# A change to a kernel

A Trainium2 kernel in Tile. Each change is traced through the code before it is run; then its result is given, and at the end why.

## The inputs

From the reference program:

~~~python
D_MODEL = 1024
BATCH = 1
SEQ = 1024
DEPTH = 1
GRID_W = 64
CTX_LEN = 256
N_HEADS = 8
HEAD_DIM = 64
ATTN_W = N_HEADS * HEAD_DIM
WIN_ROWS_MAX = 8
WIN_COLS = 16
FOURIER_GROUPS = 4
FOURIER_GROUP_DIM = 64
FOURIER_W = FOURIER_GROUPS * FOURIER_GROUP_DIM
CONV_W = 256
CONV_K = 31
N_BRANCHES = 3
NORM_EPS = 1e-6
IN_SIZES = (ATTN_W,) * 4 + (FOURIER_W,) * 2 + (CONV_W,) * 3 + (D_MODEL,) * N_BRANCHES
IN_W = sum(IN_SIZES)
kernel_name = 'hybrid_natten_fourier_conformer_prefix_block'
_drawn_inputs = setup_inputs
def setup_inputs(seed: int = 0) -> dict:
    key = jax.random.key(seed)
    ks = jax.random.split(key, 20)
    def nrm(k, shape, s):
        return jax.random.normal(k, shape, jnp.float32) * s
    return {
        'x': nrm(ks[0], (BATCH, SEQ, D_MODEL), 1.0),
        'c': nrm(ks[1], (BATCH, D_MODEL), 1.0),
        'ctx': nrm(ks[2], (BATCH, CTX_LEN, D_MODEL), 1.0),
        'c_ctx': nrm(ks[3], (D_MODEL,), 1.0),
        'w_mod': nrm(ks[4], (DEPTH, D_MODEL, 3 * D_MODEL), 0.5 * D_MODEL ** -0.5),
        'b_mod': nrm(ks[5], (DEPTH, 3 * D_MODEL), 0.01),
        'g_pre': 1.0 + nrm(ks[6], (DEPTH, D_MODEL), 0.02),
        'g_post': 1.0 + nrm(ks[7], (DEPTH, D_MODEL), 0.02),
        'w_in': nrm(ks[8], (DEPTH, D_MODEL, IN_W), D_MODEL ** -0.5),
        'rpb': nrm(ks[9], (DEPTH, N_HEADS, 2 * WIN_ROWS_MAX - 1, 2 * WIN_COLS - 1), 0.5),
        'w_four': nrm(ks[10], (DEPTH, FOURIER_W, FOURIER_W), FOURIER_W ** -0.5),
        'conv_dw': nrm(ks[11], (DEPTH, CONV_K, CONV_W), CONV_K ** -0.5),
        'conv_db': nrm(ks[12], (DEPTH, CONV_W), 0.01),
        'conv_ln_g': 1.0 + nrm(ks[13], (DEPTH, CONV_W), 0.02),
        'conv_ln_b': nrm(ks[14], (DEPTH, CONV_W), 0.01),
        'w_pw': nrm(ks[15], (DEPTH, CONV_W, CONV_W), CONV_W ** -0.5),
        'p_attn': nrm(ks[16], (DEPTH, ATTN_W, D_MODEL), ATTN_W ** -0.5),
        'p_four': nrm(ks[17], (DEPTH, FOURIER_W, D_MODEL), FOURIER_W ** -0.5),
        'p_conv': nrm(ks[18], (DEPTH, CONV_W, D_MODEL), CONV_W ** -0.5),
        'w_out': nrm(ks[19], (DEPTH, D_MODEL, D_MODEL), D_MODEL ** -0.5),
    }
def setup_inputs(seed=0):
    import zlib
    import numpy as np
    out = dict(_drawn_inputs(seed))
    spreads = {}
    factors = {'b_mod': 5.172,
     'g_pre': 6.523,
     'g_post': 25.982,
     'rpb': 5.323,
     'conv_db': 50.985,
     'conv_ln_g': 39.654,
     'conv_ln_b': 64.0}
    for name, (base, spread) in spreads.items():
        noise = np.random.default_rng([zlib.crc32(name.encode()), seed]).standard_normal(out[name].shape)
        drawn = base * np.exp(spread * noise) if base else spread * noise
        out[name] = jnp.asarray(drawn.astype(out[name].dtype))
    for name, factor in factors.items():
        out[name] = (out[name] * factor).astype(out[name].dtype)
    return out
~~~

## The kernel

This version passes the check below. Parts that the changes do not touch are left out, as marked.

~~~python
import math
from contextlib import ExitStack
import numpy as np
import concourse.bass as bass
import concourse.tile as tile
from concourse import mybir
from concourse._compat import with_exitstack
from concourse.masks import make_identity
F32 = mybir.dt.float32
F32R = mybir.dt.float32r
BF16 = mybir.dt.bfloat16
AF = mybir.ActivationFunctionType
ALU = mybir.AluOpType
PSUM = bass.MemoryType.PSUM
DRAM = bass.MemoryType.DRAM
P = 128
D = 1024
T = 1024
TC = 256
KT = D // P
EPS = 1e-6
OFF = 1.0e30
BIG = 3.0e38
GW = 64
ROWS = T // GW
CONV_K = 31
PADL = CONV_K // 2
RPB_R0 = 5
RPB_ROWS = 26
RPB_PITCH = 32
# ... lines 31 to 44 stand in the diff
    def after(later, earlier):
        tc.add_manual_dep(later.ins, earlier.ins.name,
                          mybir.DependencyInfo(mybir.DependencyClass.NoSync, mybir.DependencyReason.DATA),
                          reason="issue order")
    def pools(stack, **kw):
        return stack.enter_context(tc.tile_pool(reuse_waits="tile", **kw))
    dpool = ctx.enter_context(tc.tile_pool(name="dpool", bufs=1, space=DRAM))
    vd = dpool.tile([T + TC, D], F32, name="vd")
    fcd = dpool.tile([8, P, T], F32, name="fcd")
    thd = dpool.tile([16, P, T], F32, name="thd")
    rsd = dpool.tile([1, T], F32, name="rsd")
    wsd = dpool.tile([8, P, 1024], F32, name="wsd")
    cst = ctx.enter_context(tc.tile_pool(name="cst", bufs=1))
    wp = ctx.enter_context(tc.tile_pool(name="wp", bufs=2))
    hstack = ctx.enter_context(ExitStack())
    hp = pools(hstack, name="hp", bufs=1)
    colt = cst.tile([P, NCOL], F32, name="colt")
    sp.dma_start(colt, cols)
    ident = cst.tile([P, P], F32, name="ident")
    make_identity(nc, ident)
    mhalf = cst.tile([P, 1], F32, name="mhalf")
    pool.memset(mhalf, -0.5)
    ones = cst.tile([P, P], F32, name="ones")
    pool.memset(ones, 1.0)
    hb = cst.tile([P, 4], F32, name="hb")
    dve.tensor_scalar(out=hb, in0=colt[:, COL_LG:COL_LG + 4], scalar1=0.5, scalar2=None, op0=ALU.mult)
    hh = [hp.tile([P, T], F32R, tag=f"hh{k}", name=f"hh{k}") for k in range(KT)]
    hl = [hp.tile([P, T], F32R, tag=f"hl{k}", name=f"hl{k}") for k in range(KT)]
    def split(src, hi, lo, lo_eng=None):
        return act.copy(hi, src), (lo_eng or pool).tensor_tensor(out=lo, in0=src, in1=f32(hi), op=ALU.subtract)
    wq = []
    held = []
    state = {"raw": 0, "spl": 0, "grain": 2}
    def wreq(ap, k, n, parts=1, lo=None):
        wq.append([ap, k, n, None, None, None, parts, lo])
        return len(wq) - 1
    def emit_raw(i):
        while state["raw"] <= min(i, len(wq) - 1):
            e = wq[state["raw"]]
            t = wp.tile([P, e[1], e[2]], F32, tag="raw", bufs=2, name=f"raw{state['raw']}")
            sp.dma_start(t, e[0])
            e[3] = t
            state["raw"] += 1
    def emit_split(i):
        while state["spl"] <= min(i, len(wq) - 1):
            j = state["spl"]
            emit_raw(j)
            e = wq[j]
            if e[6] == 0:
                state["spl"] += 1
# ... lines 95 to 103 stand in the diff
            state["spl"] += 1
    def wget(i):
        emit_split(i)
        emit_raw(i + 1)
        emit_split(i + 1)
        emit_raw(i + 2)
        return wq[i][4], wq[i][5]
    def wcol(c0, parts=1):
        return wreq(w_in[:, c0:c0 + P].rearrange("(k p) c -> p k c", p=P), KT, P, parts)
    def mm3(ps, wh, wl, mh, ml, start, stop, **kw):
        pe.matmul(ps, wh, mh, start=start, stop=False, **kw)
        pe.matmul(ps, wh, ml, start=False, stop=False, **kw)
        pe.matmul(ps, wl, mh, start=False, stop=stop, **kw)
    def tokens_half(pm, wh, wl, half):
        ps = pm.tile([P, 512], F32, tag="m", name="ps")
        s = slice(half * 512, half * 512 + 512)
        for k in range(KT):
            mm3(ps, wh[:, k], wl[:, k], hh[k][:, s], hl[k][:, s], k == 0, k == KT - 1)
            if (k + 1) % state["grain"] == 0 and k < KT - 1:
# ... lines 123 to 125 left out
        ps = None
# ... lines 127 to 135 left out
    i_s = [[0, 0, 0] for _ in range(8)]
# ... lines 137 to 140 left out
    for what in border:
# ... lines 142 to 144 left out
        elif what[0] == "k":
            i_kc[n] = wcol(K0 + n * P)
        elif what[0] == "d":
# ... lines 148 to 155 left out
    for what in sum(plan, []) + ["s1"]:
# ... lines 157 to 159 left out
        elif what[0] == "q":
            i_q[n] = wcol(Q0 + n * P, 2)
        elif what[0] == "g":
# ... lines 163 to 167 left out
    for kind, d, c0 in ([("s", 14, SF0 + 6 * P), ("s", 10, SF0 + 2 * P), ("s", 2, SC0 + 2 * P), ("s", 4, SC0 + 4 * P), ("s", 6, SC0 + 6 * P), ("g", 6, GC0), ("g", 4, GF0), ("g", 0, GA0)]
                        + [("a", d, SA0 + d * P) for d in range(0, 8, 2)]):
        pairs.append((kind, d, [wcol(c0 + i * P, 0) for i in range(2)]))
    for d in range(8):
        i_p[d] = wreq(pst[:, d * P:(d + 1) * P].rearrange("(k p) c -> p k c", p=P), KT, P)
    st = ExitStack()
    stm = ExitStack()
    p0 = pools(stm, name="p0", bufs=1)
    pz = pools(stm, name="pz", bufs=2)
    pst0 = pools(st, name="pst0", bufs=2, space=PSUM)
    ps0 = pools(st, name="ps0", bufs=1, space=PSUM)
    sman = ExitStack()
    sman.enter_context(tc.manual_schedule(engines={
        mybir.EngineType.PE, mybir.EngineType.Activation, mybir.EngineType.DVE, mybir.EngineType.Pool,
        mybir.EngineType.SP}))
# ... lines 183 to 221 stand in the diff
        return xt
    def norm_scale(xt, pl, jp, jtag, eng=None):
        jk = jp.tile([P, D], F32, tag=jtag, name="sq", bufs=1)
        ms = pl.tile([P, 1], F32, tag="ms", name="ms", bufs=3)
        if eng is dve:
            dve.tensor_tensor_reduce(out=jk, in0=xt, in1=xt, scale=1.0 / D, scalar=EPS, op0=ALU.mult,
                                     op1=ALU.add, accum_out=ms)
        else:
            ss = pl.tile([P, 1], F32, tag="ss", name="ss", bufs=3)
            act.activation(jk, xt, AF.Square, accum_out=ss)
            dve.tensor_scalar(out=ms, in0=ss, scalar1=1.0 / D, scalar2=EPS, op0=ALU.mult, op1=ALU.add)
        rs = pl.tile([P, 1], F32, tag="rs", name="rs", bufs=3)
# ... lines 234 to 251 stand in the diff
        tp = pst0.tile([P, 512], F32, tag="tp", name="tp")
# ... lines 253 to 264 stand in the diff
        t = h32s[k, h] = pz.tile([P, 512], F32, tag="h32", name="h32", bufs=3)
        src = xT[k][:, H[h]]
        if eng is act:
            act.activation(t, src, AF.Identity, scale=av[:, k:k + 1], bias=sv[:, k:k + 1])
        else:
            dve.tensor_scalar(out=t, in0=src, scalar1=av[:, k:k + 1], scalar2=sv[:, k:k + 1],
                              op0=ALU.mult, op1=ALU.add)
    def h_split(k, h, eng=None):
        split(h32s.pop((k, h)), hh[k][:, H[h]], hl[k][:, H[h]], eng)
    def h_part(k, h, eng=None, meng=act):
        h_mod(k, h, meng)
# ... lines 276 to 281 stand in the diff
                if lo:
                    pe.matmul(c_ps[c][h], wh[:, cs], hl[k][:, H[h]], start=False, stop=k == KT - 1)
# ... lines 284 to 392 stand in the diff
    cva = pools(sb, name="cva", bufs=1, side="right")
    gt = pools(sb, name="gt", bufs=2, side="right")
    su = ExitStack()
    cv = pools(su, name="cv", bufs=1, side="right")
    UE, UW = 529, 1060
    u = [cv.tile([P, UW], F32, name=f"u{c}") for c in range(2)]
    cacc = [cva.tile([P, T + 2], F32, name=f"cacc{c}") for c in range(2)]
    for c in range(2):
        pool.memset(u[c][:, 0:7], 0.0)
        pool.memset(u[c][:, 519:UE + 8], 0.0)
        pool.memset(u[c][:, UE + 520:], 0.0)
    def glu(c, h, ca, cb):
        th = gt.tile([P, 512], F32, tag="gth", name="th")
        act.activation(th, cb, AF.Tanh, scale=0.5)
        dst = u[c].rearrange("p (r x) -> p r x", r=2)[:, :, 7 + 256 * h:263 + 256 * h]
        th, ca = (v.rearrange("p (x r) -> p r x", r=2) for v in (th, ca))
        dve.scalar_tensor_tensor(out=dst, in0=th, scalar=1.0, in1=ca, op0=ALU.add, op1=ALU.mult)
    dwt = colt[:, COL_DW:COL_DW + 2 * CONV_K]
    dve.tensor_scalar(out=dwt, in0=dwt, scalar1=0.5, scalar2=None, op0=ALU.mult)
# ... lines 412 to 419 left out
    def fir(acc, src, ws, n, first=None):
        for k, w in enumerate(ws):
            v = src[:, k:k + n]
            if k > 0:
                tc.keep_in_program_order(dve.scalar_tensor_tensor(
                    out=acc, in0=v, scalar=w, in1=acc, op0=ALU.mult, op1=ALU.add))
            elif first is None:
                after(dve.tensor_scalar(out=acc, in0=v, scalar1=w, scalar2=None, op0=ALU.mult), ctx_scaled[-1])
            else:
                dve.scalar_tensor_tensor(out=acc, in0=v, scalar=w, in1=first, op0=ALU.mult, op1=ALU.subtract)
            yield
    def conv_gen(c):
        bias = colt[:, COL_DB + c:COL_DB + c + 1]
        uo, ue = u[c][:, 0:527], u[c][:, UE:UE + 528]
        pa, pb = cacc[c][:, 0:513], cacc[c][:, 514:]
        yield from fir(pa, ue, [wk(c, k) for k in range(0, CONV_K, 2)], 513)
        yield from fir(cb_, uo, [wk(c, k) for k in range(1, CONV_K, 2)], 512)
# ... lines 437 to 443 left out
    for h in range(2):
        glu(0, h, c_ps[0][h], c_ps[2][h])
    ca1 = [cv.tile([P, 512], F32, name=f"ca1{h}") for h in range(2)]
    for h in range(2):
        act.copy(ca1[h], c_ps[1][h])
# ... lines 449 to 453 left out
    def taps(n):
        for _ in range(n):
            next(conv, None)
    man = ctx.enter_context(ExitStack())
    man.enter_context(tc.manual_schedule(engines={mybir.EngineType.PE}))
    fx = ExitStack()
    kcp = pools(fx, name="kcp", bufs=1)
    kctx = [kcp.tile([P, 2, TC], F32R, name=f"kctx{p}") for p in range(4)]
    bx = ExitStack()
    hcp = pools(bx, name="hcp", bufs=1)
    ch_ = [hcp.tile([P, TC], F32R, name=f"ch{k}") for k in range(KT)]
    cl_ = [hcp.tile([P, TC], F32R, name=f"cl{k}") for k in range(KT)]
    yf = [hcp.tile([P, T], F32, name=f"yf{m}") for m in range(2)]
    fa = pools(bx, name="fa", bufs=1)
    uts = [fa.tile([P, T], F32, tag=f"fold{c}", name=f"ut{c}") for c in range(2)]
    bs = ExitStack()
# ... lines 470 to 473 left out
    def defer(n, f):
        if now[0] is None:
            f()
        else:
            later.append((now[0] + n, f))
    def put_k(dst, ps, s):
        for h_, (a, b) in enumerate(((0, 64), (64, 0))):
            act.activation(dst[a:a + 64, h_, s], ps[a:a + 64], AF.Copy, scale=-0.125)
            def low(h_=h_, a=a, b=b):
                dve.scalar_tensor_tensor(out=dst[b:b + 64, h_, s], in0=ps[a:a + 64], scalar=-0.125,
                                         in1=f32(dst[a:a + 64, h_, s]), op0=ALU.mult, op1=ALU.subtract)
            defer(1 + h_, low)
    def gate_tile(wi, pmx, tmp, pre, post):
        wh, wl = wget(wi)
        for h in range(2):
# ... lines 489 to 492 left out
            act.activation(th, ps, AF.Tanh, scale=0.5)
            s = slice(h * 512, h * 512 + 512)
            def gate(th=th, ps=ps, s=s):
                dve.scalar_tensor_tensor(out=th, in0=th, scalar=1.0, in1=ps, op0=ALU.add, op1=ALU.mult)
                pool.tensor_tensor(out=post(s), in0=pre(s), in1=th, op=ALU.mult)
# ... lines 498 to 507 left out
    def vtag():
        vcount.append(0)
        i = len(vcount) % 4
        return {"tag": "vs", "bufs": 2} if i < 2 else {"tag": ("e32", "o32")[i - 2], "bufs": 1}
    def value_part(ch, wi, tiles):
        wh, wl = wget(i_v[ch][wi])
        for t in range(10):
            for kk in range(4):
                k = 4 * wi + kk
                if t < 8:
                    lh, ll = hh[k][:, t * P:(t + 1) * P], hl[k][:, t * P:(t + 1) * P]
                else:
                    lh, ll = ch_[k][:, (t - 8) * P:(t - 7) * P], cl_[k][:, (t - 8) * P:(t - 7) * P]
                mm3(tiles[t // 2][:, t % 2], lh, ll, wh[:, kk], wl[:, kk], k == 0 and t % 2 == 0,
                    k == KT - 1, skip_group_check=True)
            yield
            if wi == 1 and t % 2 == 1:
                for i in range(2):
                    vs = hb2["p"].tile([P, 2, 4, 64], F32R, **vtag(), name="vs")
                    psv = tiles[t // 2][:, i].rearrange("p (a b c) -> p a b c", a=2, b=2)
                    act.copy(vs[:, :, 0:4:3], psv)
                    dve.tensor_tensor(out=vs[:, :, 1:3], in0=psv, in1=f32(vs[:, :, 0:4:3]), op=ALU.subtract)
                    sp.dma_start(vd[(t - 1 + i) * P:(t + i) * P, ch * 512:(ch + 1) * 512],
                                 f32(vs.rearrange("p a b c -> p (a b c)")))
    def context_keys(p):
        wh, wl = wget(i_kc[p])
        ps = pm.tile([P, 256], F32, tag="m", name="ps")
        for k in range(KT):
            mm3(ps, wh[:, k], wl[:, k], ch_[k], cl_[k], k == 0, k == KT - 1)
            if k == 3:
                yield
        put_k(kctx[p], ps, slice(0, TC))
        yield
    def dft_part(ch, i, eo):
        wh, wl = wget(i_dft[ch][i])
        eo.append(pm.tile([P, 2, 256], F32, tag="m", name="eo"))
        for m in range(2):
            ms = slice(m * P, (m + 1) * P)
# ... lines 546 to 550 left out
        for m in range(2):
# ... lines 552 to 557 left out
            if ch == 0:
                dve.tensor_tensor(out=yf[m][:, T - 1:T - 256:-1], in0=es[:, 1:], in1=pso[:, 1:], op=ALU.add)
            else:
                dve.tensor_tensor(out=yf[m][:, T - 256:T - 512:-1], in0=es, in1=pso, op=ALU.add)
                pool.tensor_copy(yf[m][:, 512:513], edge[m][:, 1:2])
    def put_th(row):
        def use(h, v):
            th = gt.tile([P, 512], F32, tag="gth", name="th")
            act.activation(th, v, AF.Tanh, scale=0.5)
            sp.dma_start(thd[row][:, h * 512:h * 512 + 512], th)
        return use
    hb2 = {}
    def main_b():
        for c in range(2):
            yield from col_tile(i_uf[c], lambda h, v: act.copy(uts[c][:, h * 512:h * 512 + 512], v))
        yield from col_tile(i_cb1, lambda h, v: glu(1, h, ca1[h], v))
        for what in border:
            n = int(what[1])
            if what[0] == "v":
                if what[2] == "0":
                    tiles = [pm.tile([P, 2, 256], F32, tag="m", name="ps") for _ in range(5)]
                yield from value_part(n, int(what[2]), tiles)
            elif what[0] == "k":
                yield from context_keys(n)
            elif what[0] == "d":
# ... lines 583 to 587 left out
        for m in range(2):
            sp.dma_start(fcd[4 + m], yf[m])
    main = main_b()
    tap = {"rate": 0, "acc": 0.0}
    def adv(n):
        for _ in range(n):
# ... lines 594 to 598 left out
    cxs = ExitStack()
    cx = pools(cxs, name="cx", bufs=1)
    cz = pools(cxs, name="cz", bufs=2)
    cts = [norm_load(ctxt, i, cx) for i in range(2)]
    ctx_scaled = [f() for f in [norm_scale(t, cx, cz, "junk") for t in cts]]
    adv(12)
    for k in range(KT):
        adv(1)
        tp = pt_.tile([P, 256], F32, tag="t", name="tp")
        for i in range(2):
            pe.transpose(tp[:, i * P:(i + 1) * P], cts[i][:, k * P:(k + 1) * P], ident)
        h32 = cz.tile([P, 256], F32, tag="h32", name="h32")
        act.activation(h32, tp, AF.Identity, scale=avc[:, k:k + 1], bias=svc[:, k:k + 1])
# ... lines 612 to 614 left out
    fs_ = ExitStack()
# ... lines 616 to 618 left out
    def half_load(src, shape, tag, bp, b2, rtag=None):
        r = b2.tile(shape, F32, tag=rtag or f"cr{tag}", name=f"r_{tag}", bufs=2 if rtag else 1)
        sp.dma_start(r, src)
        hi = bp.tile(shape, F32R, name=f"h_{tag}")
        lo = bp.tile(shape, F32R, name=f"l_{tag}")
        split(r, hi, lo)
        return hi, lo
# ... lines 626 to 628 left out
    ef, of, alt = [], [], []
    def fold(c):
# ... lines 631 to 633 left out
        rev = ut[:, T - 1:512:-1]
# ... lines 635 to 642 left out
        ef.append((eh, el))
        of.append((oh, ol))
    def fold_alt(c):
# ... lines 646 to 649 left out
        dve.tensor_tensor(out=df, in0=ut[:, 0:T:2], in1=ut[:, 1:T:2], op=ALU.subtract)
# ... lines 651 to 653 left out
        alt.append((ah, al))
# ... lines 655 to 659 left out
    for si, (bh_, bl_) in enumerate(((bch, bcl), (bsh, bsl))):
        for k in range(2):
# ... lines 662 to 664 left out
            lo = fa.tile([P, 256], F32R, name=f"wcl{si}{k}")
            split(ps, hi, lo, dve)
            wch[si][k] = (hi, lo)
# ... lines 668 to 684 left out
        ps = pt_.tile([P, 2], F32, tag="t", name="ps")
# ... lines 686 to 693 left out
    for _ in main:
# ... lines 695 to 733 left out
    def q_tile(p):
        wh, wl = wget(i_q[p])
        for h in range(2):
            qd = a1.tile([P, 2, 2, 4, P], F32R, tag="qd", name="qd", bufs=3)
            for v in tokens_half(pm, wh, wl, h):
# ... lines 739 to 741 left out
                def put(h_, a, b, v=v, qd=qd):
                    src = v[a:a + 64].rearrange("p (r j c) -> p j r c", r=8, j=4)
# ... lines 744 to 771 left out
    act.activation(omat, ones, AF.Copy, scale=1.0 / 256.0)
# ... lines 773 to 775 left out
    def split_ln(src):
        hi = b2.tile([P, 512], F32R, tag="lnh", name="hi", bufs=4)
        lo = b2.tile([P, 512], F32R, tag="lnl", name="lo", bufs=4)
# ... lines 779 to 786 left out
    for h, s in enumerate(halves):
# ... lines 788 to 792 left out
        for c in range(2):
            dve.tensor_tensor(out=cacc[c][:, s], in0=cacc[c][:, s], in1=mean, op=ALU.subtract)
            tq.append(b2.tile([P, 512], F32, tag="lnq", name="t"))
# ... lines 796 to 799 left out
        pv_ = psc.tile([P, 4, 2], F32, tag="sc", name="pv_")
# ... lines 801 to 833 left out
    for _ in main:
# ... lines 835 to 871 left out
    live = {}
# ... lines 873 to 877 left out
    WIN = (lambda n: 0, lambda n: TC)
    CTX = (lambda n: n, lambda n: 0)
# ... lines 880 to 908 left out
    def exps(p, a, j, h_):
# ... lines 910 to 912 left out
        sc = scf[:, 512 - n:512 + TC] if h_ == 0 else scf[:, 512 + TC:1024 + n]
# ... lines 914 to 919 left out
        act.activation(pr, pr, AF.Exp, scale=-1.0, bias=mn, accum_out=sums)
# ... lines 921 to 928 left out
    def turn(p, a, j, h_):
        n, kw = 12 * WJ[j], 4 * WJ[j]
        pr, _ = live.pop(("pr", p, a, j, h_))
        tp = ppt.tile([P, 8, P], F32, tag="tp", name="tp")
        for b in range(5):
            w0, c0 = WIN[h_](n), CTX[h_](n)
            src = pr[:, w0 + b * kw:w0 + (b + 1) * kw] if b < 3 else pr[:, c0 + (b - 3) * P:c0 + (b - 2) * P]
            pe.transpose(tp[0:(kw if b < 3 else P), b], src, ident)
        live["tp", p, a, j, h_] = tp
    def turn_hi(p, a, j, h_):
        tp = live.pop(("tp", p, a, j, h_))
# ... lines 940 to 943 left out
    def turn_lo(p, a, j, h_):
        pt, tp = live["pt", p, a, j, h_]
# ... lines 946 to 951 left out
        vt, (pt, _) = live["vt", p, a, j], live.pop(("pt", p, a, j, h_))
# ... lines 953 to 987 left out
    for i in range(NU + 4):
        n = i % 16
        if n == 0:
            for _ in cur:
                pass
            if i < NU:
                cur, left = fill_pair(i // 16), 16 * len(plan[i // 16])
                if i > 0:
                    attn.append(aop.tile([P, T], F32, tag="attn", name=f"attn{i // 16}", bufs=2))
# ... lines 997 to 1017 left out
        for _ in range(share):
# ... lines 1019 to 1057 left out
        (b11, l11), (b12, l12), _, (b22, l22) = parts(k)
# ... lines 1059 to 1073 left out
    def h_split(n, *ks):
        for k in ks:
            split(ts[n, k], *bop[n][k], pool if n == 4 else dve)
# ... lines 1077 to 1079 left out
        return [wp.tile([P, KT, P], F32R, tag=t, name=nm) for t in ("whi", "wlo")]
# ... lines 1081 to 1091 left out
    def prep_a(n):
        if n < NP:
            emit_raw(pairs[n][2][1])
        a11, a12, _, _ = blocks(n)
# ... lines 1096 to 1106 left out
    def prep_b(n, which=(0, 1)):
# ... lines 1108 to 1137 left out
        act.activation(th, src, AF.Tanh, scale=0.5)
        sp.dma_start(row[:, H[h]], th)
    def emit_gate(n, i, h, src):
# ... lines 1141 to 1143 left out
        kind, d, _ = pairs[n]
# ... lines 1145 to 1307 left out
    def wt(n, j, eng):
        i0, i1 = ((1, 0), (3, 4), (3, 1), (2, 5))[n]
        wr[4 + n, j] = wr[1, j] if n == 2 else hw((8, 10, None, 6)[n] + j, f"wt{n}{j}")
        eng.tensor_tensor(out=wr[4 + n, j], in0=wr[i0, j], in1=wr[i1, j], op=ALU.subtract)
    def wstore(n):
        for j in range(2):
            sp.dma_start(wsd[2 * n + j], wr[4 + n, j])
# ... lines 1315 to 1321 left out
    def wload(i):
        b, j = WB[i // 2], i % 2
        r0 = (b // 2) * 512 + j * 256
        t = wld[i] = (gp.tile([P, T], F32, tag=f"g{WL[i]}", name=f"wl{i}") if i in WL else
                      wp.tile([P, T], F32, tag="raw", name=f"wl{i}", bufs=2))
        sp.dma_start(t.rearrange("p (k c) -> p k c", k=2),
                     w_out[r0:r0 + 256, (b % 2) * 512:(b % 2) * 512 + 512].rearrange("(k p) c -> p k c", p=P)
                     if b < 4 else wsd[2 * (b - 4) + j].rearrange("p (k c) -> p k c", k=2))
    def wsplit(i, lo=None):
        b, j = WB[i // 2], i % 2
        v = [hp.tile([P, T], F32R, tag=hslot[t], name=f"wo{i}") if i < 7 else slot(t, f"wo{i}") for t in WD[i]]
        split(wld[i] if i in wld else wr[b, j], *v, lo or dve)
        for k in range(2):
            wop[WK[i // 2]][2 * j + k] = tuple(t[:, H[k]] for t in v)
    csil = cst.tile([P, KT], F32, name="csil")
    cth = cst.tile([P, KT], F32, name="cth")
# ... lines 1338 to 1340 left out
    def gw_load(k):
        if k < 8:
            t = gws[k] = hw((12, 13, 15)[k % 3], "gw")
            sp.dma_start(t, wgate[k * P:(k + 1) * P, :])
    def gate_rows(k):
        if k == 0:
            act.activation(cth, colt[:, COL_C:COL_C + KT], AF.Tanh, scale=0.5)
            dve.scalar_tensor_tensor(out=csil, in0=cth, scalar=1.0, in1=colt[:, COL_C:COL_C + KT],
                                     op0=ALU.add, op1=ALU.mult)
            dve.tensor_scalar(out=gacc, in0=gws[0], scalar1=csil[:, 0:1], scalar2=None, op0=ALU.mult)
        else:
            dve.scalar_tensor_tensor(out=gacc, in0=gws[k], scalar=csil[:, k:k + 1], in1=gacc,
                                     op0=ALU.mult, op1=ALU.add)
            if k > 0:
                gw_load(k + 2)
    def grow_load():
        for i in range(2):
            grow.append(hw(12 + i, "grow"))
            sp.dma_start(grow[i], dap(rows2, i * D, [[0, P], [1, D]]))
    def gate_end():
        ggb = gate["ggb"] = hw(15, "ggb")
        for s in H:
            ps = bank("ps")
            pe.matmul(ps, ones, gacc[:, s], start=True, stop=True)
            dve.scalar_tensor_tensor(out=ggb[:, s], in0=ps, scalar=0.5, in1=grow[0][:, s], op0=ALU.mult, op1=ALU.add)
            pool.tensor_tensor(out=ggb[:, s], in0=ggb[:, s], in1=grow[1][:, s], op=ALU.mult)
    thq = {}
    def th_load(d):
        for h in range(2):
            for b in (1, 2):
                t = thq[d, b, h] = tmp("th") if b == 1 else swp.tile([P, 512], F32, tag="sw", name="th")
                sp.dma_start(t, thd[d + 8 * (b == 1)][:, H[h]])
    def project(d):
        wh, wl = wget(i_p[d])
        for h in range(2):
            s = H[h]
            thq[d, 0, h] = mg[d][:, s]
            for b, (k0, k1) in enumerate(((0, 4), (4, 6), (6, 8))):
# ... lines 1379 to 1382 left out
                dve.scalar_tensor_tensor(out=t, in0=t, scalar=1.0, in1=ps, op0=ALU.add, op1=ALU.mult)
# ... lines 1384 to 1387 left out
    def side(d, h):
# ... lines 1389 to 1397 left out
        if d == 1:
            wt(0, h, dve)
        elif d == 2:
            wt(1, h, dve)
            wt(2, h, pool)
            if h == 0:
                wstore(0)
        elif d == 3:
            wt(3, h, dve)
# ... lines 1407 to 1409 left out
        elif d == 4 and h == 0:
            wstore(3)
        elif d == 5 and h == 0:
            grow_load()
        elif d == 6 and h == 0:
# ... lines 1415 to 1422 left out
        for i in WS.get((d, h), ()):
# ... lines 1424 to 1432 left out
    ssum = cst.tile([P, 16], F32, name="ssum")
# ... lines 1434 to 1437 left out
    xts = {}
    def x_load(n):
        for i in range(2):
            t = xts[n, i] = wp.tile([P, D], F32, tag="raw", name="xt", bufs=2)
            r = (n - NP + 4 * i) * P
            sp.dma_start(t, x[r:r + P, :])
    def emit_out(n, i, h, src):
# ... lines 1445 to 1448 left out
        sq = d3.tile([P, 512], F32, tag="tmp", name="sq", bufs=2)
        act.activation(sq, src, AF.Square, accum_out=ss)
        if first:
            v = vrow[t] = d3.tile([P, 1], F32, tag="v", name="v", bufs=4)
            dve.tensor_scalar(out=v, in0=ss, scalar1=1.0 / D, scalar2=16.0 * EPS, op0=ALU.mult, op1=ALU.add)
        elif (i, h) == (1, 0):
            v = vrow[t]
            dve.scalar_tensor_tensor(out=v, in0=ss, scalar=1.0 / D, in1=v, op0=ALU.mult, op1=ALU.add)
        y = yrow[t, h] = src
        if (i, h) == (1, 0):
            y = yrow[t, h] = d3.tile([P, 512], F32, tag="c", name="y")
            dve.tensor_tensor(out=y, in0=src, in1=ggb[:, H[h]], op=ALU.mult)
        elif (n, i, h) == (NP + 3, 0, 1):
            y = yrow[t, h] = swp.tile([P, 512], F32, tag="sw", name="y")
            dve.tensor_tensor(out=y, in0=src, in1=ggb[:, H[h]], op=ALU.mult)
        else:
            pool.tensor_tensor(out=y, in0=y, in1=ggb[:, H[h]], op=ALU.mult)
# ... lines 1466 to 1468 left out
        if i == 0:
            dve.scalar_tensor_tensor(out=v, in0=ss, scalar=1.0 / D, in1=v, op0=ALU.mult, op1=ALU.add)
        rs = d3.tile([P, 1], F32, tag="rs", name="rs", bufs=2)
        pool.tensor_tensor(out=rs, in0=v, in1=mhalf, op=ALU.pow)
        xt = xts[n, i]
        def end(h, eng=dve):
            s = H[h]
            y = yrow[t, h]
            if eng is dve:
                dve.scalar_tensor_tensor(out=xt[:, s], in0=y, scalar=rs, in1=xt[:, s], op0=ALU.mult, op1=ALU.add)
            else:
                act.activation(y, y, AF.Identity, scale=rs)
                pool.tensor_tensor(out=xt[:, s], in0=xt[:, s], in1=y, op=ALU.add)
            sp.dma_start(out[t * P:(t + 1) * P, s], xt[:, s])
        end(1 - h)
        if (n, i) == (NP + 3, 0):
            ends.append(lambda: end(h, pool))
# ... lines 1486 to 1493 left out
    for ks in (slice(0, 3), slice(3, 4)):
        split(a12[:, ks], *(v[:, ks] for v in dst), dve)
# ... lines 1496 to 1565 left out
def _masks():
    m = np.full((P, 6, 384), OFF, np.float32)
    for a in range(2):
        for jt, (j, W, C) in enumerate(((0, 24, 0), (1, 32, 8), (3, 24, 40))):
            v = m[:, a * 3 + jt, :12 * W].reshape(8, 16, 12, W)
# ... lines 1571 to 1576 left out
def _constants():
    n = np.arange(512)
    ph = 2.0 * np.pi * ((n[:, None] * n[None, :]) % 1024) / 1024.0
    d = np.arange(64)
    pd = 2.0 * np.pi * ((d[:, None] * d[None, :]) % 64) / 64.0
    bc, bs = np.zeros((P, P)), np.zeros((P, P))
    for i in range(2):
        s = slice(64 * i, 64 * i + 64)
        bc[s, s], bs[s, s] = np.cos(pd) / 256.0, np.sin(pd) / 256.0
    return [a.astype(np.float32) for a in (bc, bs, np.cos(ph), np.sin(ph))]
def kernel(**inputs):
    import concourse.bacc as bacc
    from concourse.bass_utils import run_bass_kernel_spmd
    g = {k: np.asarray(v) for k, v in inputs.items()}
    def col(v, n):
        return v.reshape(n, P).T
    wm, bm = g["w_mod"][0], g["b_mod"][0]
    dw = g["conv_dw"][0]
    rpbp = np.zeros((8, RPB_ROWS, RPB_PITCH), np.float32)
# ... lines 1596 to 1605 stand in the diff
        "pst": np.concatenate([g["p_attn"][0], g["p_four"][0], g["p_conv"][0]]),
        "w_out": g["w_out"][0], "masks": _masks(), "bdc": bc, "bds": bs, "dcos": dc, "dsin": dsn,
    }
    nc = bacc.Bacc("TRN2", target_bir_lowering=False, num_devices=1)
    feed, aps = {}, []
    for name, a in arrays.items():
        a = np.ascontiguousarray(a)
        feed[f"in_{name}_dram"] = a
        aps.append(nc.dram_tensor(f"in_{name}_dram", a.shape, mybir.dt.from_np(a.dtype), kind="ExternalInput").ap())
    o = nc.dram_tensor("out_0_dram", (T, D), F32, kind="ExternalOutput").ap()
    with tile.TileContext(nc) as tc:
        block_kernel(tc, *aps, o)
    r = run_bass_kernel_spmd(nc, [feed], core_ids=[0])
    return r.results[0]["out_0_dram"].reshape(1, T, D)
~~~

## The check

Each version is built for the chip and then run in the instruction-level simulator with its race detector on. The run must end, and the outputs must be finite and agree with the reference within bounds. A version can fail by a data race, a semaphore race, a deadlock, NaN or inf, wrong values, a read of memory that it has not written, or a refusal by the build. The simulator fills memory that was never written with NaN and refuses most reads of bytes that still belong to an earlier tile. Tile gives a tile its slot at its first write; tiles of one tag take their slots in the order in which the code first writes them, while other ready work may be reordered; a deadlock over slots is found when the kernel is built. The race detector takes semaphore waits and drains, with what follows from them, as order. Queue order serves between TensorE's matmuls and transposes, except in the row-tile case below; on another engine it does not order a compute instruction's write after an earlier compute instruction's read, whatever the distance. It also counts as data races, when nothing orders them, two engines on one PSUM bank and 32-partition quadrant, reads included; two matmuls from different row tiles of one tiling mode into one bank and quadrant; and two Pool instructions in which different Q7 cores both read or both write the same 16 partitions, the cores being counted from each operand's start partition. A wait on an engine's compute instruction covers its earlier compute instructions. Most reads of SBUF or PSUM bytes last written under another tensor's name are refused, padding included.

## Change 1, to the kernel above

~~~diff
--- before.py
+++ after.py
@@ -31,14 +31,14 @@
 Q0, K0, V0, GA0, UF0, GF0, CA0, CB0, GC0, SA0, SF0, SC0 = (
     0, 512, 1024, 1536, 2048, 2304, 2560, 2816, 3072, 3328, 4352, 5376,
 )
-COL_BSH, COL_BSC, COL_GPRE, COL_C, COL_DB, COL_LG, COL_LB, COL_DW = 0, 8, 16, 24, 32, 34, 36, 38
+COL_BSH, COL_BSC, COL_GPRE, COL_C, COL_DB, COL_LG, COL_LB, COL_DW = 0, 8, 16, 24, 40, 42, 44, 46
 NCOL = COL_DW + 2 * CONV_K
 def dap(ap, offset, dims):
     return bass.AP(tensor=ap.tensor, offset=ap.offset + offset, ap=dims)
 def f32(ap):
     return ap.bitcast(F32)
 @with_exitstack
-def block_kernel(ctx: ExitStack, tc: tile.TileContext, x, ctxt, cvec, cctx, wmodt, wgate,
+def block_kernel(ctx: ExitStack, tc: tile.TileContext, x, ctxt, wmodp, wgate,
                  rows2, cols, w_in, rpbp, w_four, w_pw, pst, w_out, masks, bdc, bds, dcos, dsin, out):
     nc = tc.nc
     pe, act, dve, pool, sp = nc.tensor, nc.scalar, nc.vector, nc.gpsimd, nc.sync
@@ -95,9 +95,9 @@
                 continue
             e[4] = wp.tile([P, e[1], e[2]], F32R, tag="whi", name=f"whi{j}")
             e[5] = wp.tile([P, e[1], e[2]], F32R, tag="wlo", name=f"wlo{j}")
-            for i in range(e[6]):
-                ks = slice(i * e[1] // e[6], (i + 1) * e[1] // e[6])
-                lo = e[7][i % len(e[7])] if e[7] else state.get("lo")
+            for n in range(e[6]):
+                ks = slice(n * e[1] // e[6], (n + 1) * e[1] // e[6])
+                lo = e[7][n % len(e[7])] if e[7] else state.get("lo")
                 ops = split(e[3][:, ks], e[4][:, ks], e[5][:, ks], lo)
                 for op, prev in zip(ops, held):
                     after(op, prev)
@@ -183,39 +183,49 @@
     H = (slice(0, 512), slice(512, 1024))
     def wide(tag, name):
         return wp.tile([P, KT, P], F32, tag=tag, name=name).rearrange("p k c -> p (k c)")
-    def row_load(src, tag):
-        r = wide("wlo", f"sr_{tag}")[0:1]
-        sp.dma_start(r, src)
-        return r, p0.tile([P, D], F32, name=f"sb_{tag}")
-    def row_act(b, h, ps):
-        act.activation(b[:, H[h]], ps, AF.Tanh, scale=0.5)
-    def row_end(b, h, ps):
-        dve.scalar_tensor_tensor(out=b[:, H[h]], in0=b[:, H[h]], scalar=1.0, in1=ps, op0=ALU.add, op1=ALU.mult)
-    def row_half(r, b, h):
-        ps = pst0.tile([P, 512], F32, tag="tp", name="ps")
-        pe.matmul(ps, ones[0:1, :], r[:, H[h]], start=True, stop=True)
-        row_act(b, h, ps)
-        row_end(b, h, ps)
+    sct = p0.tile([P, KT, 32], F32, name="sct")
+    pool.memset(sct, 0.0)
+    cth2 = p0.tile([P, 2 * KT], F32, name="cth2")
+    act.activation(cth2, colt[:, COL_C:COL_C + 2 * KT], AF.Tanh, scale=0.5)
+    dve.scalar_tensor_tensor(out=sct.rearrange("p k v -> p v k")[:, 0:2], scalar=1.0,
+                             in0=cth2.rearrange("p (v k) -> p v k", v=2),
+                             in1=colt[:, COL_C:COL_C + 2 * KT].rearrange("p (v k) -> p v k", v=2),
+                             op0=ALU.add, op1=ALU.mult)
+    sel = p0.tile([P, 4], F32, name="sel")
+    idq = ident.rearrange("p (j c) -> p j c", j=4)
+    dve.tensor_tensor(out=sel.rearrange("p (s v) -> p s v", s=2), in0=idq[:, 0:2, 0:2], in1=idq[:, 2:4, 0:2],
+                      op=ALU.add)
+    dve.tensor_scalar(out=sel, in0=sel, scalar1=0.5, scalar2=None, op0=ALU.mult)
+    dve.tensor_scalar(out=colt[:, COL_BSC:COL_BSC + KT], in0=colt[:, COL_BSC:COL_BSC + KT], scalar1=1.0,
+                      scalar2=None, op0=ALU.add)
     wts = {}
-    def load_mod(kt):
-        wts[kt] = []
-        for s in range(2):
-            if kt < 5:
-                t = pz.tile([P, D], F32, tag="wmod", name="wt", bufs=NB)
-            else:
-                t = p0.tile([P, D], F32, tag=f"x{2 * (kt - 5) + s}", name="wt")
-            sp.dma_start(t, wmodt[s * D + kt * P:s * D + (kt + 1) * P, :])
-            wts[kt].append(t)
-    def modulation(kt, row, av, sv, which=(0, 1)):
-        m = pz.tile([P, 1], F32, tag="mm", name="m")
-        for s in which:
-            jk = pz.tile([P, D], F32, tag="junk", name="jk", bufs=1)
-            dve.tensor_tensor_reduce(out=jk, in0=wts[kt][s], in1=row, scale=0.5,
-                                     scalar=colt[:, 8 * s + kt:8 * s + kt + 1],
-                                     op0=ALU.mult, op1=ALU.add, accum_out=m if s else sv[:, kt:kt + 1])
-        if 1 in which:
-            dve.scalar_tensor_tensor(out=av[:, kt:kt + 1], in0=m, scalar=1.0,
-                                     in1=colt[:, COL_GPRE + kt:COL_GPRE + kt + 1], op0=ALU.add, op1=ALU.mult)
+    mps = {}
+    mods = [cst.tile([P, 2, KT], F32, name=f"mods{v}") for v in range(2)]
+    sv, av, svc, avc = mods[0][:, 0], mods[0][:, 1], mods[1][:, 0], mods[1][:, 1]
+    def mod_load(a, k):
+        t = wts[a, k] = pz.tile([P, D], F32, tag="wmod", name="wt", bufs=8)
+        sp.dma_start(t, wmodp[(a * KT + k) * P:(a * KT + k + 1) * P, :])
+    def mod_rows(a, k):
+        if k == 0:
+            mps[a] = (ps0.tile([P, 512], F32, tag="c2_1", name="mps", bufs=1) if a == 0 else
+                      pst0.tile([P, 512], F32, tag="tp", name="mps"))
+        for i in range(2):
+            for s in range(2):
+                j = 2 * i + s
+                pe.matmul(mps[a][32 * j:32 * j + 32], sct[:, k + i], wts[a, k + i][:, s * 512:(s + 1) * 512],
+                          start=k == 0, stop=k == KT - 2)
+    def mod_cols(a):
+        r = p0.tile([P, 512], F32, tag="mrow", name="mrow", bufs=1)
+        act.copy(r, mps[a])
+        ps = pst0.tile([P, 4, 4], F32, tag="tp", name="mc")
+        for q in range(4):
+            pe.matmul(ps[:, q], r[:, q * P:(q + 1) * P], sel, start=True, stop=True)
+        ks = slice(4 * a, 4 * a + 4)
+        for v in range(2):
+            dve.tensor_tensor(out=mods[v][:, :, ks], in0=ps.rearrange("p q (s v) -> p s q v", s=2)[:, :, :, v],
+                              in1=colt[:, 0:2 * KT].rearrange("p (s k) -> p s k", s=2)[:, :, ks], op=ALU.add)
+            dve.tensor_tensor(out=mods[v][:, 1, ks], in0=mods[v][:, 1, ks],
+                              in1=colt[:, COL_GPRE + 4 * a:COL_GPRE + 4 * a + 4], op=ALU.mult)
     def norm_load(src, i, pl):
         xt = pl.tile([P, D], F32, tag=f"x{i}", name=f"x{i}")
         sp.dma_start(xt, src[i * P:(i + 1) * P, :])
@@ -234,18 +244,13 @@
         pool.tensor_tensor(out=rs, in0=ms, in1=mhalf, op=ALU.pow)
         return lambda e=dve: (act.mul(xt, xt, rs) if e is act else
                               dve.tensor_scalar(out=xt, in0=xt, scalar1=rs, scalar2=None, op0=ALU.mult))
-    av = cst.tile([P, KT], F32, name="av")
-    sv = cst.tile([P, KT], F32, name="sv")
-    avc = cst.tile([P, KT], F32, name="avc")
-    svc = cst.tile([P, KT], F32, name="svc")
-    NB, XK = 11, (6, 7)
     w0 = {}
-    c_ps = [[ps0.tile([P, 512], F32, name=f"c{c}_{h}") for h in range(2)] for c in range(3)]
+    c_ps = [[None, None] for _ in range(3)]
     def w0_load(k):
         w0[k] = [pz.tile([P, 384], F32, tag="w0r", name="wr", bufs=3)]
         sp.dma_start(w0[k][0], w_in[k * P:(k + 1) * P, CA0:CA0 + 384])
     def w0_split(k):
-        w0[k] += [pz.tile([P, 384], F32R, tag=f"w0{x}", name=f"w0{x}", bufs=3) for x in "hl"]
+        w0[k] += [pz.tile([P, 384], F32R, tag=f"w0{x}", name=f"w0{x}", bufs=5) for x in "hl"]
         split(*w0[k])
     xT = {}
     def turn(k, h):
@@ -253,12 +258,7 @@
         for i in range(4):
             pe.transpose(tp[:, i * P:(i + 1) * P], xts[h * 4 + i][:, k * P:(k + 1) * P], ident)
         if h == 0:
-            if k < 6:
-                xT[k] = wide(("raw", "whi", "wlo")[k // 2], f"xT{k}")
-            elif k == 6:
-                xT[k] = p0.tile([P, D], F32, tag="sq", name="xT6", bufs=1)
-            else:
-                xT[k] = pz.tile([P, D], F32, tag="wmod", name="xT7", bufs=NB)
+            xT[k] = wide(("whi", "wlo")[k // 2], f"xT{k}") if k < 4 else p0.tile([P, D], F32, name=f"xT{k}")
         act.copy(xT[k][:, H[h]], tp)
     h32s = {}
     def h_mod(k, h, eng):
@@ -276,6 +276,9 @@
         h_split(k, h, eng)
     def c_part(k, h):
         _, wh, wl = w0[k]
+        if k == 0:
+            for c in range(3):
+                c_ps[c][h] = ps0.tile([P, 512], F32, tag=f"c{c}_{h}", name=f"c{c}_{h}", bufs=1)
         for lo in range(2):
             for c in range(3):
                 cs = slice(c * P, (c + 1) * P)
@@ -284,109 +287,96 @@
                 else:
                     pe.matmul(c_ps[c][h], wh[:, cs], hh[k][:, H[h]], start=k == 0, stop=False)
                     pe.matmul(c_ps[c][h], wl[:, cs], hh[k][:, H[h]], start=False, stop=False)
-    crow = row_load(cvec, "c")
-    xts = [norm_load(x, i, p0) for i in range(4)]
-    load_mod(0)
-    w0_load(0)
-    xts += [norm_load(x, i, p0) for i in range(4, 8)]
-    load_mod(1)
-    w0_load(1)
-    load_mod(2)
-    w0_load(2)
-    load_mod(3)
     def scales(i, eng=None):
         return norm_scale(xts[i], p0, p0 if eng is None else pz, "sq" if eng is None else "junk", eng)
-    row_half(*crow, 0)
-    sc = scales(0)
-    row_half(*crow, 1)
-    sc()
-    scales(1)()
-    sc2, sc3 = scales(2), scales(3)
-    sc2(act)
-    modulation(0, crow[1], av, sv, (0,))
-    sc3(act)
-    modulation(0, crow[1], av, sv, (1,))
+    xts = [norm_load(x, i, p0) for i in range(4)]
+    mod_load(0, 0)
+    mod_load(0, 1)
+    w0_load(0)
+    for k in range(2, KT):
+        mod_load(0, k)
+    w0_load(1)
+    xts += [norm_load(x, i, p0) for i in range(4, 8)]
+    w0_load(2)
+    w0_load(3)
+    for k in range(KT):
+        mod_load(1, k)
+    sc0 = scales(0)
+    sc1 = scales(1, dve)
+    sc0()
+    sc2 = scales(2)
+    sc1()
+    sc3 = scales(3, dve)
+    sc2()
+    sc3()
+    mod_rows(0, 0)
     w0_split(0)
-    w0_load(3)
-    turn(0, 0)
-    turn(1, 0)
+    for k in range(4):
+        turn(k, 0)
+    mod_rows(0, 2)
+    for k in range(4, KT):
+        turn(k, 0)
+    mod_rows(0, 4)
+    mod_rows(0, 6)
+    mod_cols(0)
+    w0_split(1)
     h_mod(0, 0, dve)
-    sc4 = scales(4, dve)
     h_split(0, 0, dve)
-    turn(2, 0)
+    h_mod(1, 0, dve)
+    h_split(1, 0, dve)
+    c_part(0, 0)
+    sc4 = scales(4)
+    h_mod(2, 0, dve)
+    h_split(2, 0, dve)
+    w0_split(2)
     sc4()
-    sc5 = scales(5)
-    sc6 = scales(6, dve)
-    turn(3, 0)
-    c_part(0, 0)
+    c_part(1, 0)
+    sc5 = scales(5, dve)
+    sc6 = scales(6)
     sc5()
+    h_mod(3, 0, dve)
+    h_split(3, 0, dve)
+    w0_split(3)
     sc6()
+    c_part(2, 0)
     sc7 = scales(7)
     sc7()
-    turn(4, 0)
-    turn(5, 0)
-    modulation(1, crow[1], av, sv, (0,))
-    turn(6, 0)
-    turn(7, 0)
-    crow = crow[1]
-    xrow = p0.tile([P, D], F32, name="sb_x")
-    load_mod(4)
-    load_mod(5)
+    c_part(3, 0)
+    mod_rows(1, 0)
+    for k in range(2):
+        turn(k, 1)
+        h_mod(k, 1, dve)
+        h_split(k, 1, dve)
+    for k in range(2, KT):
+        turn(k, 1)
+        if k < 4:
+            h_mod(k, 1, dve)
+            h_split(k, 1, dve)
+        if k in (2, 4, 6):
+            c_part(k // 2 - 1, 1)
     w0_load(4)
-    load_mod(6)
-    turn(0, 1)
-    turn(1, 1)
-    h_mod(0, 1, dve)
-    modulation(1, crow, av, sv, (1,))
-    h_split(0, 1)
-    w0_split(1)
-    turn(2, 1)
-    turn(3, 1)
-    h_part(1, 0, None, dve)
-    c_part(0, 1)
-    h_mod(1, 1, dve)
-    turn(4, 1)
-    h_split(1, 1)
-    c_part(1, 0)
-    modulation(2, crow, av, sv)
-    w0_split(2)
     w0_load(5)
-    h_mod(2, 0, dve)
-    h_mod(2, 1, dve)
-    modulation(3, crow, av, sv, (0,))
-    turn(5, 1)
-    h_split(2, 0, dve)
-    turn(6, 1)
-    c_part(1, 1)
-    h_split(2, 1, dve)
-    turn(7, 1)
-    load_mod(7)
-    xraw = p0.tile([P, D], F32, tag="x6", name="xraw")
-    sp.dma_start(xraw, dap(cctx, 0, [[0, P], [1, D]]))
-    modulation(3, crow, av, sv, (1,))
-    for k in range(2, KT):
-        if k == 5:
-            act.activation(xrow, xraw, AF.Tanh, scale=0.5)
-        if k == 6:
-            dve.scalar_tensor_tensor(out=xrow, in0=xrow, scalar=1.0, in1=xraw, op0=ALU.add, op1=ALU.mult)
+    w0_split(4)
+    mod_rows(1, 2)
+    mod_rows(1, 4)
+    c_part(3, 1)
+    mod_rows(1, 6)
+    mod_cols(1)
+    w0_split(5)
+    emit_raw(1)
+    h_part(4, 0, dve, dve)
+    h_part(4, 1, dve)
+    for k in range(4, KT):
         if k + 2 < KT:
-            modulation(k + 2, crow, av, sv)
-        if k + 1 < KT:
-            w0_split(k + 1)
-        if k + 4 < KT:
-            w0_load(k + 4)
-        if k == 4:
-            emit_raw(1)
-        if k == KT - 1:
-            emit_split(0)
+            w0_load(k + 2)
         for h in range(2):
             if k + 1 < KT:
-                h_part(k + 1, h)
+                h_part(k + 1, h, dve)
             c_part(k, h)
-        if k in XK:
-            modulation(XK.index(k), xrow, avc, svc)
-    for k in range(len(XK), KT):
-        modulation(k, xrow, avc, svc)
+        if k + 2 < KT:
+            w0_split(k + 2)
+        if k == 5:
+            emit_split(0)
     sman.close()
     stm.close()
     sb = ExitStack()
@@ -1596,10 +1586,11 @@
     rpbp[:, RPB_R0:RPB_R0 + 15, :31] = g["rpb"][0]
     bc, bs, dc, dsn = _constants()
     arrays = {
-        "x": g["x"][0], "ctx": g["ctx"][0], "c": g["c"], "c_ctx": g["c_ctx"][None],
-        "wmodt": wm[:, :2 * D].T, "wgate": wm[:, 2 * D:],
+        "x": g["x"][0], "ctx": g["ctx"][0],
+        "wmodp": wm[:, :2 * D].reshape(KT, P, 2, 2, 512).transpose(3, 0, 1, 2, 4).reshape(2 * D, D),
+        "wgate": wm[:, 2 * D:],
         "rows2": np.stack([bm[2 * D:], g["g_post"][0]])[None],
-        "cols": np.concatenate([col(bm[:D], 8), col(bm[D:2 * D], 8), col(g["g_pre"][0], 8), col(g["c"][0], 8),
+        "cols": np.concatenate([col(bm[:D], 8), col(bm[D:2 * D], 8), col(g["g_pre"][0], 8), col(g["c"][0], 8), col(g["c_ctx"], 8),
                                 col(g["conv_db"][0], 2), col(g["conv_ln_g"][0], 2), col(g["conv_ln_b"][0], 2),
                                 dw[:, :P].T, dw[:, P:].T], axis=1),
         "w_in": g["w_in"][0], "rpbp": rpbp, "w_four": g["w_four"][0], "w_pw": g["w_pw"][0],
~~~

### Trace

**Step 1. Hunks in order.**
- Header: `COL_DB, COL_LG, COL_LB, COL_DW` become 40, 42, 44, 46; `cvec, cctx, wmodt` leave the signature and `wmodp` enters.
- `emit_split`: the inner loop variable is renamed from `i` to `n`.
- Modulation: DVE row reductions give way to matmuls through `sct`, `sel`, `mps`, `mrow`, with results in `mods[v]`. `wmod` gets bufs=8.
- `w0h`/`w0l` go from 3 to 5 bufs, and `c_ps` tiles are made in `c_part(0,h)`.
- `turn`: xT0..3 sit in `whi`/`wlo`, xT4..7 in p0.
- The prologue schedule is rewritten.
- Host: `wmodp` is a permuted array, and `cols` gains `c_ctx`.

**Step 2. Columns.** `cols` is bsh 0..7, bsc 8..15, gpre 16..23, c 24..31, c_ctx 32..39, db 40, ln_g 42, ln_b 44, taps 46. NCOL = 46 + 62 = 108. The array order x, ctx, wmodp, wgate, rows2, cols, w_in matches the signature.

**Step 3. `emit_split` and the `while` on `i`.** The old inner loop overwrote `i`, so a call stopped after one nonempty split unless the index was small. Does the true `i` split more? In `wget(i)`, `emit_split(i)` leaves spl at least i+1, so `emit_split(i + 1)` makes at most one split. Entries with parts 0 took `continue`, which never changed `i`. The printed calls behave alike; `emit_split` calls in left-out lines cannot be judged.

**Step 4. Values of the modulation.** `reshape(KT, P, 2, 2, 512).transpose(3, 0, 1, 2, 4)` puts wm[128k+p, 1024s+512a+n] at row (8a+k)·128+p, column 512s+n, exactly what `mod_load(a, k)` and the slice `s * 512` fetch. `sct[p,k,v]` = (tanh(c/2)+1)·c, with v=1 from columns 32..39, and the other 30 columns are zero from `pool.memset(sct, 0.0)`. Matmul j=2i+s writes partitions 32j..32j+31: at k=0 j=0,1 take row 0 and j=2,3 take row 1; at k=6 they take rows 6 and 7. Thus quadrants 0,1 hold even k and quadrants 2,3 odd k. `sel[p, 2s+v]` is 0.5 at p=32s+v and p=64+32s+v, which adds the two parities and supplies the half of silu. `ps[:, q]` then holds channel 128(4a+q)+c, and `ks` is 4a..4a+3. The scale adds bsc+1 (1 is added to `colt` once, beforehand), then multiplies by gpre. Values agree with the old form.

**Step 5. Bits in the shared bank.** Four groups are open in one bank with `start=k == 0`. Does one start clear another's bits? The Trainium skill's PSUM page measures the zero region as the bank times the quadrants written, and calls groups in different quadrants independent. M=32 covers exactly one quadrant. All use 128 contraction rows, so they differ only in column tile, not row tile. `act.copy(r, mps[a])` reads 128 written partitions. In `mod_cols` the four q matmuls each start and stop without later accumulation, so cleared bits do no harm.

**Step 6. PSUM slots.** ps0 has six tags, pst0 has two slots: eight banks. `mps[0]` uses `c2_1`; its last reader is the copy in `mod_cols(0)`, and the next tile of the tag is written in `c_part(0, 1)`, traced later. `mps[1]` takes one `tp` slot at `mod_rows(1, 0)` and holds it until `mod_cols(1)`. Do turns (0..7, 1) starve? Slots come from the free ones, so the other slot serves each turn: PE waits for `act.copy(xT[k]...)`, which needs only that transpose and earlier Act work. `mc` then takes the second slot while `mps[1]` is drained. No cycle.

**Step 7. SP queue.** wmod: loads (0,0..7) fill eight slots. `w0_load(3)` is the fourth `w0r` tile with 3 bufs, and waits for `w0_split(0)`. That split sits on Act behind the squares of x0 and x2, all loaded earlier, and on Pool behind the pows. x4..x7 are queued before this wait. `mod_load(1, 0)` waits for `mod_rows(0, 0)`; (1,6) and (1,7) wait for `mod_rows(0, 6)`, which PE reaches through turns (·,0) needing only x0..x3. `mod_rows(1, 0)` comes later on PE. Nothing ahead needs a later load.

**Step 8. w0 and h order.** Splits 0..4 fill five `w0h` slots; `w0_split(5)` needs slot 0, last read by `c_part(0, 1)` in the k=2 trip, earlier in code. Trip k=4 loads 6 (the raw of 3 was split long before), splits 6 at its end, into a slot freed by `c_part(1, 1)`. Split 7 in trip 5 uses that of `c_part(2, 1)`. Halves: `c_part(3, 1)` follows `h_split(3, 1)`; `c_part(4, h)` follows `h_part(4, h)`; trip 7 adds no part. `h_mod` for k<4 reads columns from `mod_cols(0)`, and k≥4 comes after `mod_cols(1)`. Every operand has a writer.

**Step 9. xT, rs and raw slots.** xT0,1 take both `whi`, xT2,3 both `wlo`; last reads are `h_mod(k, 1, dve)` for k<4, before `emit_split(0)` in trip 5. Two `raw` buffers are free for `emit_raw(1)`. xT4..7 carry distinct names, as `u{c}` does in simultaneous use. `rs` peaks at two or three live against bufs=3.

**Step 10. Space in bytes.** p0: x 32768, sq 4096, xT4..7 16384, mrow 2048, sct 1024, cth2 64, sel 32, small 288 = 56704. pz: wmod 32768, junk 4096, w0r 4608, w0h and w0l 15360, h32 6144 = 62976. hp 65536, wp's printed tags 24576, cst's printed tiles about 1792. Sum 211584 against about 208 KiB (about 212,800): about 1,200 bytes spare. p0+pz grew by 5152 from 114528. Any further cst tile is in left-out lines, so this closes only for what is printed.

**Step 11. Operands.** The `mods` additions read one PSUM input and one SBUF input on DVE, both at partition 0. The transposed views step partitions only in dim 0. `sct` and weights are F32 on both sides of the matmul; N=512 is one bank. Pool touches no PSUM. The removed row matmuls and `xraw` broadcast leave no printed reader behind.

**Step 12. Weighing.** No fault was found. The riskiest new access is the `mps` accumulation, four open groups in one bank, closed by `mps[a][32 * j:32 * j + 32]` giving each its own quadrant. What remains is the narrow space margin and how the builder views those open groups. The forecast is a pass.

Verdict before the run: it passes the check (chance of passing: 84 in 100).

### Result

The version passed the check.

## Why change 1 passed

A near version deadlocked:

~~~text
DeadlockException: Deadlock detected!
Tile raw4_931 (needed by I-932, InstDMACopy from kernel.py::85) is waiting for a slot of tag 'raw' of pool 'wp' (bufs=2); all of that tag's slots are held by raw2_633, raw3_843.
Tile whi2_635 (needed by I-637, InstTensorCopy from kernel.py::74) is waiting for a slot of tag 'whi' of pool 'wp' (bufs=2); all of that tag's slots are held by whi0_613, whi1_623.
If the tiles on a line above must be live at the same time, raise bufs= for their tag or give some of them another tag.
  line 1607, in kernel: with tile.TileContext(nc) as tc:
~~~

From that version to this one:

~~~diff
--- before.py
+++ after.py
@@ -96,7 +96,7 @@
             e[4] = wp.tile([P, e[1], e[2]], F32R, tag="whi", name=f"whi{j}")
             e[5] = wp.tile([P, e[1], e[2]], F32R, tag="wlo", name=f"wlo{j}")
-            for i in range(e[6]):
-                ks = slice(i * e[1] // e[6], (i + 1) * e[1] // e[6])
-                lo = e[7][i % len(e[7])] if e[7] else state.get("lo")
+            for n in range(e[6]):
+                ks = slice(n * e[1] // e[6], (n + 1) * e[1] // e[6])
+                lo = e[7][n % len(e[7])] if e[7] else state.get("lo")
                 ops = split(e[3][:, ks], e[4][:, ks], e[5][:, ks], lo)
                 for op, prev in zip(ops, held):
~~~

`emit_split(0)` was moved from the trip `k == KT - 1` to the end of trip 5, and trip 6 still issues `h_part(7, h, dve)`, whose hi half is an `act.copy`. Activation runs there in program order under `manual_schedule`, so any split in that call that must wait for a `whi` slot blocks trip 6.

The line that keeps it right is `for n in range(e[6])`. The bound in `while state["spl"] <= min(i, len(wq) - 1)` stays 0, so the call splits entry 0 only and takes one `whi` slot.

In the near version `for i in range(e[6])` overwrote the bound with `e[6] - 1`. The message shows the result: whi0_613, whi1_623 and whi2_635 come close together, and I-637, an InstTensorCopy from the split, waits while the first two hold both slots. Likely those slots free only after PE has passed `c_part(7, ...)`, which needs the Activation copies queued behind I-637. raw2_633 then stays held by the unfinished split, so raw4_931 waits as well. The part counts of the first entries are left out; the run implies more than one.

The earlier kernel had the same shadowing. What likely protected it is that its call came in trip 7, where no `h_part` followed. The rule, slots per tag against an in-order engine, comes from the message and the check's text.

On a chip. No chip run of this version is shown, and a pass in the simulator leaves that open.

The trace in hindsight. The forecast was right, but the trace missed the real risk. Step 3 is false where it says "The printed calls behave alike": under the old loop variable the printed `emit_split(0)` went on to entries 1 and 2, as whi1_623 and whi2_635 show; under the new one it splits entry 0 alone. Step 3 tested only the calls inside `wget`, and entry 0's parts stand in left-out lines. Step 9 stopped at xT's release of `whi` and did not count how many splits the moved call makes. The sums of step 10 (56704, 62976, 211584) recount correctly. The pass settles its open doubt about space in unseen cst tiles, and, for the simulator and builder, step 12's doubt about the open groups.

To carry over. When a call that fills slots is moved ahead of other work on an engine held in program order, count how many tiles that call makes, and check whether an inner loop reuses the name that bounds the outer `while`.
